# A change to a kernel

A Trainium2 kernel in raw Bass. Each change is traced through the code before it is run; then its result is given, and at the end why.

## The inputs

From the reference program:

~~~python
D_MODEL = 1024
BATCH = 1
SEQ = 2048
DEPTH = 1
CHUNK = 64
N_META = 16
PAD_FRONT = CHUNK - N_META
NORM_EPS = 1e-6
ROPE_THETA = 10000.0
NEG_INF = -1e30
ATT_HEADS = 8
ATT_KV_HEADS = 2
ATT_GROUP = ATT_HEADS // ATT_KV_HEADS
ATT_HEAD_DIM = 64
ATT_WIDTH = ATT_HEADS * ATT_HEAD_DIM
WINDOW = 128
WINDOW_CHUNKS = WINDOW // CHUNK
GLA_HEADS = 4
GLA_DK = 64
GLA_DV = 128
GLA_WIDTH = GLA_HEADS * GLA_DV
GLA_KEY_WIDTH = GLA_HEADS * GLA_DK
GLA_GATE_RANK = 16
GLA_GATE_TAU = 16.0
MIX_WIDTH = ATT_WIDTH + GLA_WIDTH
FFN_HIDDEN = ((8 * D_MODEL + 3 * 256 - 1) // (3 * 256)) * 256
ATT_KV_WIDTH = ATT_KV_HEADS * ATT_HEAD_DIM
IN_PROJ_WIDTH = SPLIT_POINTS[-1] + GLA_GATE_RANK
kernel_name = "hymba_gla_swa_sink_hybrid"
_drawn_inputs = setup_inputs
def setup_inputs(seed: int = 0) -> dict:
    key = jax.random.key(seed)
    ks = jax.random.split(key, 16)
    f32 = jnp.float32
    def nrm(k, shape, scale):
        return jax.random.normal(k, shape, f32) * scale
    def gain(k, shape):
        return 1.0 + 0.02 * jax.random.normal(k, shape, f32)
    return {
        "x": nrm(ks[0], (BATCH, SEQ, D_MODEL), 1.0),
        "meta_tokens": nrm(ks[1], (N_META, D_MODEL), 1.0),
        "mix_norm_g": gain(ks[2], (DEPTH, D_MODEL)),
        "w_in": nrm(ks[3], (DEPTH, D_MODEL, IN_PROJ_WIDTH), D_MODEL ** -0.5),
        "w_gla_gate": nrm(ks[4], (DEPTH, GLA_GATE_RANK, GLA_KEY_WIDTH), GLA_GATE_RANK ** -0.5),
        "b_gla_gate": nrm(ks[5], (DEPTH, GLA_KEY_WIDTH), 0.1),
        "attn_sinks": nrm(ks[6], (DEPTH, ATT_HEADS), 0.5),
        "attn_out_norm_g": gain(ks[7], (DEPTH, ATT_WIDTH)),
        "gla_out_norm_g": gain(ks[8], (DEPTH, GLA_WIDTH)),
        "w_out": nrm(ks[9], (DEPTH, MIX_WIDTH, D_MODEL), MIX_WIDTH ** -0.5),
        "ffn_norm_g": gain(ks[10], (DEPTH, D_MODEL)),
        "w_ffn_gate": nrm(ks[11], (DEPTH, D_MODEL, FFN_HIDDEN), D_MODEL ** -0.5),
        "w_ffn_up": nrm(ks[12], (DEPTH, D_MODEL, FFN_HIDDEN), D_MODEL ** -0.5),
        "w_ffn_down": nrm(ks[13], (DEPTH, FFN_HIDDEN, D_MODEL), FFN_HIDDEN ** -0.5),
        "final_norm_g": gain(ks[14], (D_MODEL,)),
    }
def setup_inputs(seed=0):
    import zlib
    import numpy as np
    out = dict(_drawn_inputs(seed))
    spreads = {}
    factors = {'b_gla_gate': 3.369,
     'attn_sinks': 8.0,
     'attn_out_norm_g': 4.836,
     'gla_out_norm_g': 8.0,
     'ffn_norm_g': 4.841,
     'final_norm_g': 2.868}
    for name, (base, spread) in spreads.items():
        noise = np.random.default_rng([zlib.crc32(name.encode()), seed]).standard_normal(out[name].shape)
        drawn = base * np.exp(spread * noise) if base else spread * noise
        out[name] = __import__('jax').numpy.asarray(drawn.astype(out[name].dtype))
    for name, factor in factors.items():
        out[name] = (out[name] * factor).astype(out[name].dtype)
    return out
~~~

## The kernel

This version passes the check below. Parts that the changes do not touch are left out, as marked.

~~~python
from contextlib import ExitStack
import concourse.bass as bass
from concourse import mybir
F32 = mybir.dt.float32
F32R = mybir.dt.float32r
ALU = mybir.AluOpType
ACT = mybir.ActivationFunctionType
AX = mybir.AxisListType
P = 128
D = 1024
KT = D // P
SEQ = 2048
CHUNK = 64
META = 16
TILES = SEQ // P
EPS = 1e-6
MASKED = -1e30
HEADS, KV_HEADS, HD = 8, 2, 64
GLA_HEADS, DK, DV, RANK = 4, 64, 128, 16
QK_SCALE = HD ** -0.5
HIDDEN = 2816
HT = HIDDEN // P
Z, K, V, Q, R = range(5)
WIDTH = [GLA_HEADS * DK + RANK, 2 * KV_HEADS * HD + GLA_HEADS * DK, GLA_HEADS * DV, HEADS * HD, GLA_HEADS * DV]
START = [sum(WIDTH[:g]) for g in range(5)]
# ... lines 26 to 31 stand in the diff
BLK = 512
BLOCKS = SEQ // BLK
RING = 4
DOWN_PARTS = [8, 8, HT - 16]
UNITS_GU = 2 * HT
UNITS_DOWN = 3 * KT
UNITS = KT + UNITS_GU + UNITS_DOWN
AHEAD = 2
FIRST_DOWN = KT + UNITS_GU
def n_ev(g, n):
    return n + 2 if g in (Z, K, V) else n + 1
def phase_a(nc, sbuf, psum, sem, dram):
    (x_tok, x_tiles, meta_tok, meta_feat, w_in, g_in, w_gate, sinks, consts, rope, rope_meta, mixed) = dram
    w_hi, w_lo = [None] * 5, [None] * 5
    for g in ORDER:
        w_hi[g] = sbuf(f"w_hi{g}", [P, KT, WIDTH[g]], F32R)
        w_lo[g] = sbuf(f"w_lo{g}", [P, KT, WIDTH[g]], F32R)
    x_hi = [sbuf(f"x_hi{i}", [P, KT * P], F32R) for i in range(2)]
    x_lo = [sbuf(f"x_lo{i}", [P, KT * P], F32R) for i in range(2)]
    x_raw = sbuf("x_raw", [P, KT * P], F32)
    x_half = sbuf("x_half", [P, D // 2], F32)
    kv = [sbuf(f"kv{i}", [P, 512], F32) for i in range(2)]
    vg = sbuf("vg", [P, 512], F32)
    q = sbuf("q", [P, 512], F32)
    rg = sbuf("rg", [P, 512], F32)
    qz = sbuf("qz", [P, WIDTH[Z]], F32)
    mz = sbuf("mz", [META, RANK], F32)
    work = sbuf("work", [P, 2 * 4 * KEYS + 2 * KT * P], F32)
    o = 0
    s = []
    for i in range(2):
        s.append(work[:, o:o + 4 * KEYS].rearrange("p (h k) -> p h k", h=4))
        o += 4 * KEYS
    pt = work[:, o:o + KT * P].rearrange("p (h q) -> p h q", h=KT)
    o += KT * P
    mix = work[:, o:o + KT * P]
    mix_att, mix_gla = mix[:, 0:512], mix[:, 512:1024]
    stage = [work[:, 512 * i:512 * i + 512] for i in range(STAGE)]
    tmp = sbuf("tmp", [P, 256], F32)
    q_t = sbuf("q_t", [P, 4, P], F32)
    qg_t = sbuf("qg_t", [P, 2, P], F32)
    z_t = sbuf("z_t", [32, P], F32)
    k_t = [sbuf(f"k_t{i}", [P, KEYS], F32) for i in range(2)]
    v_2 = [sbuf(f"v_2{i}", [P, KV_HEADS * HD], F32) for i in range(2)]
    mask = sbuf("mask", [P, KEYS], F32)
    rot = sbuf("rot", [P, 96], F32)
    rot_m = sbuf("rot_m", [META, 96], F32)
    state = [sbuf(f"state{i}", [P, 2, DV], F32) for i in range(2)]
    la = sbuf("la", [P, 256], F32)
    u = sbuf("u", [P, 256], F32)
    cst = sbuf("cst", [P, 2 * P + 2], F32)
    ident, later, in_chunk = cst[:, 0:P], cst[:, P:2 * P], cst[:, 2 * P:2 * P + 2]
    gate_w = sbuf("gate_w", [RANK + 1, 256], F32)
    gains = sbuf("gains", [P, KT], F32)
    snk = sbuf("snk", [P, HEADS], F32)
    nsnk = sbuf("nsnk", [P, HEADS], F32)
    stat = sbuf("stat", [P, 96], F32)
    x_ss, x_v, x_y, x_w, r_x = stat[:, 0:2], stat[:, 2:3], stat[:, 3:4], stat[:, 4:5], stat[:, 6:8]
    neg_m, n_max, sums, sink_e, r_den = (stat[:, 8 * i:8 * i + 8] for i in range(1, 6))
    m_ss, m_v, m_y, m_w, m_r = (stat[:, 48 + 8 * i:53 + 8 * i] for i in range(5))
    decay = stat[:, 88:92]
    proj = [psum(f"proj{i}", [P, 512], F32) for i in range(2)]
    t_a = psum("t_a", [P, 512], F32)
    t_b = psum("t_b", [P, 512], F32)
# ... lines 96 to 101 stand in the diff
    init = sem("init")
    w_hi_ok, w_lo_ok = sem("w_hi_ok"), sem("w_lo_ok")
    half_sq, x_hi_ok, x_lo_ok = sem("half_sq"), sem("x_hi_ok"), sem("x_lo_ok")
    x_sum, x_v_ok, x_ln, x_y_ok, x_newton = sem("x_sum"), sem("x_v_ok"), sem("x_ln"), sem("x_y_ok"), sem("x_newton")
    mm = [sem(f"mm{g}") for g in range(5)]
    ev = [sem(f"ev{g}") for g in range(5)]
    rk, rq = sem("rk"), sem("rq")
    m_pe, m_act, m_dve = sem("m_pe"), sem("m_act"), sem("m_dve")
    ta_mm, tq_mm, q_t_ok, z_t_ok, k_t_ok = sem("ta_mm"), sem("tq_mm"), sem("q_t_ok"), sem("z_t_ok"), sem("k_t_ok")
    gate_mm, l_ok, abs_ok, exp_ok, ln_ok, la_ok = (sem(n) for n in ("gate_mm", "l_ok", "abs_ok", "exp_ok", "ln_ok", "la_ok"))
    dec_mm, dec_ok, kdec_ok = sem("dec_mm"), sem("dec_ok"), sem("kdec_ok")
    sc_mm, sc_ok, max_ok, neg_ok, p_ok = (sem(n) for n in ("sc_mm", "sc_ok", "max_ok", "neg_ok", "p_ok"))
    sk_sum, sk_ok, den_ok, rden_ok = sem("sk_sum"), sem("sk_ok"), sem("den_ok"), sem("rden_ok")
    v2_ok, go = sem("v2_ok"), sem("go")
    ds_mm, st_ok = sem("ds_mm"), sem("st_ok")
    pt_mm, pt_a, pt_b, pv_mm, o_mm = sem("pt_mm"), sem("pt_a"), sem("pt_b"), sem("pv_mm"), sem("o_mm")
    rc_ok, sg_exp, sg_ln, sg_ok, silu_ok = sem("rc_ok"), sem("sg_exp"), sem("sg_ln"), sem("sg_ok"), sem("silu_ok")
# ... lines 119 to 124 stand in the diff
            for h in range(2):
                if not (isinstance(i, int) and i == 0 and h == 0):
                    sp.wait_ge(half_sq, i * 2 + h)
                src = meta_tok[:, 512 * h:512 * h + 512] if tile is None else x_tok[
                    bass.ts(tile, P), 512 * h:512 * h + 512]
                sp.dma_start(x_half[0:rows, :], src).then_inc(half_in, 16)
                if h == 0:
                    if not (isinstance(i, int) and i == 0):
                        sp.wait_ge(x_lo_ok, i)
                    if tile is None:
                        sp.dma_start(x_raw[:, 0:KT * META], meta_feat).then_inc(x_in, 16)
                    else:
# ... lines 137 to 150 stand in the diff
        def slot(t, has_rot, has_x):
            if has_rot:
                sp.wait_ge(rq, (t + 2) * 6)
                sp.dma_start(rot[:, :], rope[bass.ds(t + 2, 1)].rearrange("t p c -> p (t c)")).then_inc(rot_in, 16)
            if has_x:
                load_x(t + 4, t + 3)
        with sp.Fori(0, TILES - 4) as t:
            slot(t, True, True)
# ... lines 159 to 169 stand in the diff
            pool.dma_start(mixed[:, :, bass.ts(t, P)].rearrange("f p c -> p f c"), pt).then_inc(mixed_out, 16)
        with pool.Fori(0, TILES - 2) as t:
            store(t)
        ahead()
        store(TILES - 2)
        later()
        store(TILES - 1)
        pool.wait_ge(mixed_out, 16 * TILES)
    def scalar(act, ahead_1, ahead_2, out_step):
        act.preload_act_table_set("natural_log_exp_and_others")
        def prep_a(i, par, rows=P, first=False):
            n = KT * rows
            act.wait_ge(half_in, i * 32 + 16)
            act.activation(x_half[0:rows, :], x_half[0:rows, :], ACT.Square,
                           accum_out=x_ss[0:rows, 0:1]).then_inc(half_sq, 1)
            act.wait_ge(x_in, i * 16 + 16)
            act.activation(x_hi[par][:, 0:n], x_raw[:, 0:n], ACT.Copy).then_inc(x_hi_ok, 1)
        def prep_b(i, rows=P):
            act.wait_ge(half_in, i * 32 + 32)
            act.activation(x_half[0:rows, :], x_half[0:rows, :], ACT.Square,
                           accum_out=x_ss[0:rows, 1:2]).then_inc(half_sq, 1)
        def prep_c(i, rows=P):
            act.wait_ge(x_v_ok, i + 1)
            act.activation(x_y[0:rows, :], x_v[0:rows, :], ACT.Ln).then_inc(x_ln, 1)
            act.wait_ge(x_ln, i + 1)
            act.activation(x_y[0:rows, :], x_y[0:rows, :], ACT.Exp, scale=-0.5).then_inc(x_y_ok, 1)
        def evac(g, n, bank, out):
            act.wait_ge(mm[g], n_ev(g, n))
            act.activation(out, proj[bank][:, 0:WIDTH[g]], ACT.Copy, scale=out_scale(n)).then_inc(ev[g], 1)
# ... lines 199 to 232 stand in the diff
        act.activation(la[0:META, :], gla[0:META, 0:256], ACT.Copy).then_inc(m_act, 1)
        act.activation(u[0:META, :], gla[0:META, 0:256], ACT.Abs).then_inc(m_act, 1)
        act.wait_ge(m_act, 2)
        act.activation(u[0:META, :], u[0:META, :], ACT.Exp, scale=-1.0).then_inc(m_act, 1)
        act.wait_ge(m_act, 3)
        act.activation(u[0:META, :], u[0:META, :], ACT.Ln, bias=1.0).then_inc(m_act, 1)
        split_w(R)
        evac(V, 0, 1, vg[:, :])
        act.wait_ge(m_pe, 3)
        act.activation(u[0:META, :], gla[0:META, 0:256], ACT.Exp).then_inc(m_act, 1)
        act.wait_ge(mm[V], 1)
        act.wait_ge(x_newton, 6)
        prep_a(2, 1)
        prep_b(2)
        act.wait_ge(m_pe, 4)
        evac(R, 0, 0, rg[:, :])
        prep_c(2)
        def queries(t):
            act.wait_ge(tq_mm, t + 1)
            act.activation(q_t[:, :, :], t_b[:, :].rearrange("p (h q) -> p h q", h=4), ACT.Copy,
                           scale=QK_SCALE).then_inc(q_t_ok, 1)
        queries(0)
        def slot(t, p, has_next, has_prep):
            pn = 1 - p
            n = t + 1
            par_of["p"] = pn
            bank = [(pn + j) % 2 for j in range(5)]
            act.wait_ge(rc_ok, t + 1)
            act.activation(mix_gla, mix_gla, ACT.Exp, scale=-1.0).then_inc(sg_exp, 1)
            act.wait_ge(sg_exp, t + 1)
            act.activation(mix_gla, mix_gla, ACT.Ln, bias=1.0).then_inc(sg_ln, 1)
            if has_next:
                act.wait_ge(x_newton, (n + 2) * 3)
                act.wait_ge(ta_mm, t + 1)
                evac(Z, n, bank[0], qz[:, :])
            act.wait_ge(gate_mm, t + 1)
            act.activation(la[:, :], gla[:, 0:256], ACT.Copy).then_inc(l_ok, 1)
            act.activation(u[:, :], gla[:, 0:256], ACT.Abs).then_inc(abs_ok, 1)
            act.wait_ge(abs_ok, t + 1)
            act.activation(u[:, :], u[:, :], ACT.Exp, scale=-1.0).then_inc(exp_ok, 1)
            act.wait_ge(exp_ok, t + 1)
            act.activation(u[:, :], u[:, :], ACT.Ln, bias=1.0).then_inc(ln_ok, 1)
            act.wait_ge(sg_ln, t + 1)
            act.activation(mix_gla, mix_gla, ACT.Exp, scale=-1.0).then_inc(sg_ok, 1)
# ... lines 277 to 284 left out
            if has_next:
                evac(K, n, bank[1], kv[pn][:, :])
# ... lines 287 to 294 left out
            if has_next:
                evac(Q, n, bank[2], q[:, :])
# ... lines 297 to 301 left out
            act.activation(pt[:, 0:4, :], t_a[:, :].rearrange("p (h q) -> p h q", h=4), ACT.Copy).then_inc(pt_a, 1)
# ... lines 303 to 307 left out
            if has_next:
                evac(V, n, bank[3], vg[:, :])
# ... lines 310 to 313 left out
            act.activation(pt[:, 0:4, :], t_a[:, :].rearrange("p (h q) -> p h q", h=4), ACT.Copy).then_inc(pt_a, 1)
# ... lines 315 to 318 left out
            for h in range(GLA_HEADS):
                e = act.activation(mix_gla[:, h * DV:h * DV + DV], pair[h % 2][:, h // 2 * DV:h // 2 * DV + DV],
# ... lines 321 to 323 left out
            act.activation(work[:, 4 * KEYS:4 * KEYS + 512], mix_att, ACT.Square, accum_out=m_ss[:, 4:5]).then_inc(att_sq, 1)
            act.wait_ge(m_v_ok, (t + 1) * 2)
            act.activation(m_y, m_v, ACT.Ln).then_inc(m_ln, 1)
            act.wait_ge(m_ln, t + 1)
            act.activation(m_y, m_y, ACT.Exp, scale=-0.5).then_inc(m_y_ok, 1)
            if has_prep:
                prep_c(t + 3)
            if has_next:
                queries(n)
                act.wait_ge(mix_ok, t + 1)
                evac(R, n, bank[4], rg[:, :])
            else:
                for m in range(4, KT - 1):
                    out_step(m)
            act.wait_ge(mt_mm, t + 1)
            act.activation(pt[:, 0:4, :], t_a[:, :].rearrange("p (h q) -> p h q", h=4), ACT.Copy).then_inc(mt_a, 1)
            if has_next and not has_prep:
                ahead_2()
        slot(0, 0, True, True)
        slot(1, 1, True, True)
        with act.Fori(1, TILES // 2 - 1) as i:
            slot(i * 2, 0, True, True)
            slot(i * 2 + 1, 1, True, True)
        slot(TILES - 2, 0, True, False)
        slot(TILES - 1, 1, False, False)
    def vector(dve, ahead_1, ahead_2, out_step):
        def newton(v, y, w, out, done, base):
            dve.tensor_tensor(w, y, y, ALU.mult).then_inc(done, 1)
            dve.wait_ge(done, base + 1)
            dve.scalar_tensor_tensor(out=w, in0=w, scalar=-0.5, in1=v, op0=ALU.mult, op1=ALU.mult).then_inc(done, 1)
            dve.wait_ge(done, base + 2)
            dve.scalar_tensor_tensor(out=out, in0=w, scalar=1.5, in1=y, op0=ALU.add, op1=ALU.mult).then_inc(done, 1)
        def prep_lo(i, par, rows=P):
            n = KT * rows
            dve.wait_ge(x_hi_ok, i + 1)
            dve.tensor_tensor(x_lo[par][:, 0:n], x_raw[:, 0:n], x_hi[par][:, 0:n].bitcast(F32),
                              ALU.subtract).then_inc(x_lo_ok, 1)
        def prep_v(i, rows=P):
            dve.wait_ge(half_sq, i * 2 + 2)
            dve.tensor_tensor(x_w[0:rows, :], x_ss[0:rows, 0:1], x_ss[0:rows, 1:2], ALU.add).then_inc(x_sum, 1)
            dve.wait_ge(x_sum, i + 1)
            dve.tensor_scalar(x_v[0:rows, :], x_w[0:rows, :], 1.0 / D, EPS, ALU.mult, ALU.add).then_inc(x_v_ok, 1)
# ... lines 366 to 374 stand in the diff
                                         scalar=gains[:, k:k + 1], in1=w_hi[g][:, k, :].bitcast(F32),
                                         op0=ALU.mult, op1=ALU.subtract).then_inc(w_lo_ok, 1)
        def rotate(x, heads, table, done, base):
            rows = x.shape[0]
            xv = x.rearrange("p (h e d) -> p h e d", h=heads, e=2)
            tv = tmp[0:rows, 0:heads * HD].rearrange("p (h e d) -> p h e d", h=heads, e=2)
            half = HD // 2
            def tab(j, shape):
                tt = table[0:rows, half * j:half * j + half]
                for _ in range(len(shape) - 2):
                    tt = tt.unsqueeze(1)
                return tt.broadcast_to(shape)
            dve.tensor_tensor(tv[:, :, 0, :], xv[:, :, 1, :], tab(1, [rows, heads, half]), ALU.mult)
            dve.tensor_tensor(tv[:, :, 1, :], xv[:, :, 0, :], tab(2, [rows, heads, half]), ALU.mult).then_inc(done, 1)
            dve.wait_ge(done, base + 1)
            dve.tensor_tensor(xv, xv, tab(0, [rows, heads, 2, half]), ALU.mult).then_inc(done, 1)
            dve.wait_ge(done, base + 2)
            dve.tensor_tensor(x, x, tmp[0:rows, 0:heads * HD], ALU.add).then_inc(done, 1)
        dve.memset(z_t[:, :], 1.0).then_inc(init, 1)
        dve.memset(mask[:, :], 0.0).then_inc(init, 1)
        dve.memset(k_t[0][:, PREV:MKEY], 0.0).then_inc(init, 1)
        dve.memset(v_2[0][0:CHUNK, :], 0.0).then_inc(init, 1)
# ... lines 397 to 418 stand in the diff
        dve.tensor_copy(z_t[0:RANK, 0:META], t_a[0:RANK, META:2 * META]).then_inc(m_dve, 1)
        dve.wait_ge(ev[K], 2)
        dve.wait_ge(rot_in, 16)
        rotate(kv[0][:, 0:KV_HEADS * HD], KV_HEADS, rot, rk, 0)
        split_w(Q)
        dve.wait_ge(m_act, 4)
        dve.scalar_tensor_tensor(out=la[0:META, :], in0=la[0:META, :], scalar=0.0, in1=u[0:META, :],
                                 op0=ALU.min, op1=ALU.subtract).then_inc(m_dve, 1)
        dve.wait_ge(ev[Q], 1)
        dve.wait_ge(rk, 3)
        rotate(q[:, 0:256], 4, rot, rq, 0)
        dve.wait_ge(rq, 3)
        rotate(q[:, 256:512], 4, rot, rq, 3)
        split_w(R)
        dve.wait_ge(m_act, 5)
        dve.tensor_tensor(u[0:META, :], kv[1][0:META, 256:512], u[0:META, :], ALU.mult).then_inc(m_dve, 1)
        dve.wait_ge(m_pe, 4)
        dve.tensor_copy(state[1][:, :, :], pair[1][:, 0:256].rearrange("p (g v) -> p g v", g=2)).then_inc(st_ok, 1)
        prep_lo(2, 1)
        prep_v(2)
        prep_r(2, 1)
        def turned(t, p):
            dve.wait_ge(ta_mm, t + 1)
            dve.tensor_copy(z_t[0:RANK, :], t_a[0:RANK, 0:P]).then_inc(z_t_ok, 1)
            dve.tensor_copy(k_t[p][:, 0:P], t_a[:, 384:512])
            dve.tensor_copy(k_t[1 - p][:, PREV:MKEY], t_a[:, 384 + CHUNK:512])
            dve.tensor_scalar(qg_t[:, :, :], t_a[:, 128:384].rearrange("p (g q) -> p g q", g=2), DK ** -0.5, None,
                              ALU.mult).then_inc(k_t_ok, 1)
        turned(0, 0)
        def slot(t, p, has_next, has_prep):
            pn = 1 - p
            n = t + 1
            dve.wait_ge(ev[R], t + 1)
            if not (isinstance(t, int) and t == 0):
                dve.wait_ge(mt_mm, t)
            dve.tensor_scalar(mix_gla, rg[:, :], -80.0, None, ALU.max).then_inc(rc_ok, 1)
            def scores(half):
                dve.wait_ge(sc_mm, t * 2 + half + 1)
                if half and not (isinstance(t, int) and t == 0):
                    dve.wait_ge(att_sq, t)
                for b in range(2):
                    e = dve.tensor_tensor(s[half][:, 2 * b:2 * b + 2, :],
                                          pair[b][:, 0:2 * KEYS].rearrange("p (h k) -> p h k", h=2),
# ... lines 462 to 467 left out
                dve.tensor_tensor(neg_m[:, c], n_max[:, c], nsnk[:, c], ALU.min).then_inc(neg_ok, 1)
# ... lines 469 to 473 left out
            dve.tensor_tensor(rg[:, :], rg[:, :], mix_gla, ALU.mult).then_inc(silu_ok, 1)
            dve.tensor_copy(v_2[pn][0:CHUNK, :], kv[p][CHUNK:P, 128:256]).then_inc(v2_ok, 1)
# ... lines 476 to 479 left out
            dve.tensor_tensor(sink_e, snk[:, :], neg_m, ALU.add).then_inc(sk_sum, 1)
            dve.wait_ge(dec_ok, t * 2 + 2)
            dve.tensor_tensor(u[:, :], kv[p][:, 256:512], u[:, :], ALU.mult).then_inc(kdec_ok, 1)
            dve.memset(mask[0:CHUNK, PREV:MKEY], 0.0)
            if has_next:
                dve.wait_ge(ev[K], n_ev(K, n))
                dve.wait_ge(rot_in, (t + 2) * 16)
                rotate(kv[pn][:, 0:KV_HEADS * HD], KV_HEADS, rot, rk, n * 3)
# ... lines 488 to 494 left out
            for c in range(2):
# ... lines 496 to 499 left out
                for g in range(2):
                    e = dve.scalar_tensor_tensor(out=state[c][:, g, :], in0=state[1 - c][:, g, :],
                                                 scalar=decay[:, 2 * g + c:2 * g + c + 1],
                                                 in1=pair[c][:, g * DV:g * DV + DV], op0=ALU.mult, op1=ALU.add)
                e.then_inc(st_ok, 1)
            if has_next:
                dve.wait_ge(ev[Q], n_ev(Q, n))
# ... lines 507 to 517 left out
            dve.wait_ge(p_ok, t * 2 + 2)
            dve.wait_ge(sk_ok, t + 1)
            dve.tensor_tensor(sink_e, sink_e, sums, ALU.add).then_inc(den_ok, 1)
            dve.wait_ge(den_ok, t + 1)
            dve.reciprocal(r_den, sink_e).then_inc(rden_ok, 1)
            if has_prep:
                prep_lo(t + 3, p)
                prep_v(t + 3)
            dve.wait_ge(rden_ok, t + 1)
            dve.wait_ge(pv_mm, t * 2 + 2)
            dve.tensor_tensor(mix_att.rearrange("p (h d) -> p h d", h=HEADS),
                              att[:, :].rearrange("p (h d) -> p h d", h=HEADS),
                              r_den.unsqueeze(2).broadcast_to([P, HEADS, HD]), ALU.mult).then_inc(att_ok, 1)
            dve.wait_ge(o_sq, t + 1)
            dve.tensor_scalar(m_v[:, 0:4], m_ss[:, 0:4], 1.0 / DV, EPS, ALU.mult, ALU.add).then_inc(m_v_ok, 1)
            dve.wait_ge(att_sq, t + 1)
            dve.tensor_scalar(m_v[:, 4:5], m_ss[:, 4:5], 1.0 / (HEADS * HD), EPS, ALU.mult, ALU.add).then_inc(m_v_ok, 1)
            if has_next:
                turned(n, pn)
            dve.wait_ge(m_y_ok, t + 1)
            newton(m_v, m_y, m_w, m_r, m_newton, t * 3)
            dve.wait_ge(m_newton, t * 3 + 3)
            dve.tensor_scalar(mix_att, mix_att, m_r[:, 4:5], None, ALU.mult)
            for h in range(GLA_HEADS):
                c = slice(h * DV, h * DV + DV)
                e = dve.scalar_tensor_tensor(out=mix_gla[:, c], in0=pair[h % 2][:, h // 2 * DV:h // 2 * DV + DV],
                                             scalar=m_r[:, h:h + 1], in1=rg[:, c], op0=ALU.mult, op1=ALU.mult)
            e.then_inc(mix_ok, 1)
            if has_prep:
                prep_r(t + 3, p)
            if not has_next:
                for m in range(4, KT - 1):
                    out_step(m)
            dve.wait_ge(mt_mm, t + 1)
            dve.tensor_copy(pt[:, 4:8, :], t_b[:, :].rearrange("p (h q) -> p h q", h=4)).then_inc(mt_b, 1)
            if has_next and not has_prep:
                ahead_2()
        slot(0, 0, True, True)
        slot(1, 1, True, True)
        with dve.Fori(1, TILES // 2 - 1) as i:
            slot(i * 2, 0, True, True)
            slot(i * 2 + 1, 1, True, True)
# ... lines 560 to 567 stand in the diff
                f = slice(k * rows, k * rows + rows)
                pe.matmul(out, x_hi[par][:, f], w_hi[g][:, k, :], start=k == 0, stop=False)
                pe.matmul(out, x_lo[par][:, f], w_hi[g][:, k, :], start=False, stop=False)
                e = pe.matmul(out, x_hi[par][:, f], w_lo[g][:, k, :], start=False, stop=k == KT - 1)
            if ks[-1] == KT - 1:
                e.then_inc(mm[g], 1)
# ... lines 574 to 603 stand in the diff
                          rg[0:META, h * DV:h * DV + DV], start=True, stop=True)
        e.then_inc(m_pe, 1)
        def turn(t, p):
            pe.wait_ge(ev[Z], n_ev(Z, t))
            pe.transpose(t_a[0:RANK, 0:P], qz[:, 256:272], ident)
            for g in range(2):
                pe.transpose(t_a[:, P + g * P:2 * P + g * P], qz[:, g * P:g * P + P], ident)
            pe.wait_ge(rk, (t + 1) * 3)
            pe.transpose(t_a[:, 384:512], kv[p][:, 0:P], ident).then_inc(ta_mm, 1)
            pe.wait_ge(rq, (t + 1) * 6)
            for j in range(4):
                e = pe.transpose(t_b[:, j * P:j * P + P], q[:, j * P:j * P + P], ident)
            e.then_inc(tq_mm, 1)
        pe.wait_ge(m_dve, 8)
        turn(0, 0)
        def slot(t, p, has_next):
            pn = 1 - p
            n = t + 1
            bank = [(pn + j) % 2 for j in range(5)]
            first = isinstance(t, int) and t == 0
            if not has_next:
                pe.wait_ge(ev[V], n_ev(V, t))
                out_tile(0)
            if has_next:
                pe.wait_ge(x_lo_ok, n + 2)
                pe.wait_ge(ev[V], n_ev(V, t))
                project(Z, pn, bank[0])
            pe.wait_ge(z_t_ok, t + 1)
            pe.matmul(gla[:, 0:256], z_t[0:RANK + 1, :], gate_w[:, :], start=True, stop=True).then_inc(gate_mm, 1)
            def scores(half):
                for b in range(2):
                    r = slice(b * HD, b * HD + HD)
                    for j in range(2):
                        e = pe.matmul(pair[b][:, j * KEYS:j * KEYS + KEYS], q_t[r, 2 * half + j, :],
                                      k_t[p][r, :], start=True, stop=True)
                e.then_inc(sc_mm, 1)
            pe.wait_ge(k_t_ok, t + 1)
            pe.wait_ge(q_t_ok, t + 1)
            if first:
                pe.wait_ge(st_ok, 1)
            else:
                pe.wait_ge(mix_ok, t)
            scores(0)
            pe.wait_ge(ev[R], n_ev(R, t))
            if has_next:
                project(K, pn, bank[1])
# ... lines 650 to 658 left out
            if has_next:
                pe.wait_ge(ev[Z], n_ev(Z, n))
                project(Q, pn, bank[2])
# ... lines 662 to 682 left out
            for c in range(2):
                r = slice(c * CHUNK, c * CHUNK + CHUNK)
                for h in range(GLA_HEADS):
                    e = pe.matmul(pair[c][h % 2 * DK:h % 2 * DK + DK, h // 2 * DV:h // 2 * DV + DV],
                                  u[r, h * DK:h * DK + DK], vg[r, h * DV:h * DV + DV], start=True, stop=True)
            e.then_inc(ds_mm, 1)
            if has_next:
                pe.wait_ge(ev[K], n_ev(K, n))
                project(V, pn, bank[3])
            else:
                out_tile(3)
            def attend(half):
                pe.wait_ge(pt_a, t * 2 + half + 1)
                pe.wait_ge(pt_b, t * 2 + half + 1)
                for i in range(4):
# ... lines 698 to 701 left out
                    out = att[:, c * HD:c * HD + HD]
                    pe.matmul(out, pt[:, i, :], kv[p][:, dv], start=True, stop=False)
# ... lines 704 to 711 left out
            for h in range(GLA_HEADS):
                r = slice(h % 2 * DK, h % 2 * DK + DK)
                for c in range(2):
                    f = slice(c * CHUNK, c * CHUNK + CHUNK)
                    e = pe.matmul(pair[h % 2][f, h // 2 * DV:h // 2 * DV + DV], qg_t[r, h // 2, f],
                                  state[c][r, h // 2, :], start=True, stop=True)
            e.then_inc(o_mm, 1)
            if has_next:
                pe.wait_ge(ev[Q], n_ev(Q, n))
                project(R, pn, bank[4], range(1))
# ... lines 722 to 724 left out
            if has_next:
                project(R, pn, bank[4], range(1, 3))
                turn(n, pn)
                project(R, pn, bank[4], range(3, KT))
# ... lines 729 to 745 left out
def phase_b(nc, sbuf, psum, sem, dram, done_a):
# ... lines 747 to 781 left out
    w_hi_ok, w_lo_ok, w_used = sem("bw_hi_ok"), sem("bw_lo_ok"), sem("bw_used")
    gain_in, const_ok = sem("bgain_in"), sem("bconst_ok")
# ... lines 784 to 805 left out
    def sync(sp):
        sp.wait_ge(mm[K], n_ev(K, TILES - 1))
        sp.dma_start(gm[:, :], g_mix).then_inc(gain_in, 16)
        sp.dma_start(gf[:, :], g_ffn).then_inc(gain_in, 16)
        sp.dma_start(go[:, :], g_out).then_inc(gain_in, 16)
        def load(n, unit, slot, tiles=KT, free=True):
            if free:
                sp.wait_ge(w_lo_ok, n - (RING - 1))
            sp.dma_start(raw[slot][:, 0:tiles * P],
# ... lines 815 to 817 left out
        def rest(b, start):
            n0 = b * UNITS
            with sp.Fori(start, FIRST_DOWN // RING) as i:
                for j in range(RING):
                    load(n0 + i * RING + j, i * RING + j, j)
            with sp.Fori(0, UNITS_DOWN // 12) as i:
# ... lines 824 to 826 left out
        with sp.Fori(1, BLOCKS) as b:
            rest(b, 0)
        for m in range(1, KT, 2):
            sp.wait_ge(y_ok, (BLOCKS - 1) * KT + m + 1)
            sp.dma_start(out[m, :, bass.ts(BLOCKS - 1, BLK)], h[:, m, :]).then_inc(y_last, 16)
        sp.wait_ge(y_last, 16 * (KT // 2))
    def gpsimd(pool):
        def load_mix(b, m):
            pool.dma_start(mix_in[m % 4][:, :], mixed[m, :, bass.ts(b, BLK)]).then_inc(mix_ld[m % 4], 16)
        def load_x(b, m):
            pool.dma_start(x_in[m % 2][:, :], x_feat[m, :, bass.ts(b, BLK)]).then_inc(x_ld[m % 2], 16)
# ... lines 838 to 840 left out
        def ahead():
            pool.wait_ge(mixed_out, BLK // P * 16)
            pool.wait_ge(mm[K], n_ev(K, TILES - 1))
            for m in range(4):
                load_mix(0, m)
            for m in range(2):
                load_x(0, m)
# ... lines 848 to 850 left out
        def later():
            for m in range(2, KT):
                pool.wait_ge(h_mid, m - 1)
                load_x(0, m)
        def body(b, first, last):
            if not first:
                for m in range(2):
                    pool.wait_ge(h_mid, b * KT - 1 + m)
                    load_x(b, m)
                store_y(b - 1, 0)
                for m in range(KT):
                    if m + 1 < KT:
                        store_y(b - 1, m + 1)
                    if m + 2 < KT:
                        pool.wait_ge(h_mid, b * KT + m + 1)
                        load_x(b, m + 2)
# ... lines 867 to 877 left out
    def scalar(act):
        def split(n, slot, tiles=KT, free=True):
# ... lines 880 to 882 left out
            act.activation(wh[slot][:, 0:tiles * P], raw[slot][:, 0:tiles * P], ACT.Copy).then_inc(w_hi_ok, 1)
        def n_in(n, slot):
            return (n - slot) * (16 // RING) + 16
        def split_mix(b, m):
            act.wait_ge(mix_ld[m % 4], b * 32 + (m // 4 + 1) * 16)
            act.activation(u_hi[:, m, :], mix_in[m % 4][:, :], ACT.Copy, scale=gm[:, m:m + 1]).then_inc(mu_hi, 1)
        def root(i):
            act.wait_ge(sum_mm, i + 1)
            act.activation(rms[:, :], ps_s[:, :], ACT.Sqrt, bias=eps[:, :], scale=1.0 / D).then_inc(root_ok, 1)
# ... lines 892 to 898 left out
        def ahead_1():
            act.wait_ge(gain_in, 48)
# ... lines 901 to 905 left out
        def ahead_2():
# ... lines 907 to 909 left out
            act.wait_ge(mm[V], n_ev(V, TILES - 1))
# ... lines 911 to 919 left out
        def body(b, first, last):
# ... lines 921 to 926 left out
            for k in range(KT):
# ... lines 928 to 932 left out
                act.activation(u_hi[:, k, :], h[:, k, :], ACT.Copy, scale=gf[:, k:k + 1]).then_inc(u_hi_ok, 1)
            out_step(b, KT - 1)
            def gu(j, n, slot0, norm=None):
# ... lines 936 to 945 left out
                act.activation(a_hi[:, bass.ds(j, 1), :].rearrange("p a c -> p (a c)"), up[:, :], ACT.Copy).then_inc(a_hi_ok, 1)
# ... lines 947 to 969 left out
    def vector(dve):
        def split(n, slot, tiles=KT):
            dve.wait_ge(w_hi_ok, n + 1)
            c = slice(0, tiles * P)
            dve.tensor_tensor(wl[slot][:, c], raw[slot][:, c], wh[slot][:, c].bitcast(F32),
                              ALU.subtract).then_inc(w_lo_ok, 1)
        def split_mix(b, m):
            dve.wait_ge(mu_hi, b * KT + m + 1)
            dve.scalar_tensor_tensor(out=u_lo[:, m, :], in0=mix_in[m % 4][:, :], scalar=gm[:, m:m + 1],
                                     in1=u_hi[:, m, :].bitcast(F32), op0=ALU.mult, op1=ALU.subtract).then_inc(mu_lo, 1)
# ... lines 980 to 990 left out
        def finish(b, m):
            dve.scalar_tensor_tensor(out=h[:, m, :], in0=h[:, m, :], scalar=go[:, m:m + 1], in1=rms[:, :],
                                     op0=ALU.mult, op1=ALU.mult).then_inc(y_ok, 1)
        def ahead_1():
            dve.wait_ge(mm[K], n_ev(K, TILES - 1))
            dve.memset(ones[:, :], 1.0).then_inc(const_ok, 1)
            dve.memset(eps[:, :], EPS).then_inc(const_ok, 1)
            dve.wait_ge(gain_in, 48)
# ... lines 999 to 1002 left out
        def ahead_2():
# ... lines 1004 to 1006 left out
            dve.wait_ge(mm[V], n_ev(V, TILES - 1))
# ... lines 1008 to 1022 left out
        def body(b, first, last):
            n0 = b * UNITS
            def residual_lo(k):
                dve.wait_ge(u_hi_ok, b * KT + k + 1)
                dve.scalar_tensor_tensor(out=u_lo[:, k, :], in0=h[:, k, :], scalar=gf[:, k:k + 1],
                                         in1=u_hi[:, k, :].bitcast(F32), op0=ALU.mult,
# ... lines 1029 to 1041 left out
            def gu(j, par, n, slot0, norm=None):
# ... lines 1043 to 1050 left out
                dve.tensor_tensor(gate[:, :], ps_g[par][:, :], rms[:, :], ALU.mult).then_inc(g_ok, 1)
                dve.tensor_tensor(up[:, :], ps_u[par][:, :], rms[:, :], ALU.mult).then_inc(up_ok, 1)
                dve.wait_ge(silu_ok, jj + 1)
                dve.wait_ge(up_ok, jj + 1)
                dve.tensor_tensor(up[:, :], gate[:, :], up[:, :], ALU.mult).then_inc(prod_ok, 1)
# ... lines 1056 to 1083 left out
    def tensor(pe):
        def unit(psum_out, n, slot, moving_hi, moving_lo, tiles, k0=0, k_last=KT - 1, ready=None, used=None):
            pe.wait_ge(w_lo_ok, n + 1)
# ... lines 1087 to 1116 left out
        def body(b, first, last):
# ... lines 1118 to 1124 left out
            def gu(j, par, n, slot0, ready):
                if not (first and isinstance(j, int) and j < 2):
                    pe.wait_ge(up_ok, b * HT + j - 1)
                unit(ps_g[par][:, :], n, slot0, u_hi, u_lo, KT, ready=ready)
                if ready is not None:
                    sum_squares(acc_mid, b * KT + KT, b * 2)
                unit(ps_u[par][:, :], n + 1, slot0 + 1, u_hi, u_lo, KT)
# ... lines 1132 to 1140 left out
            for m in range(KT):
# ... lines 1142 to 1144 left out
                for j, tiles in enumerate(DOWN_PARTS):
# ... lines 1146 to 1154 left out
def build(nc, *dram):
    (x_tok, x_tiles, x_feat, meta_tok, meta_feat, w_in, g_in, w_gate, sinks, consts, rope, rope_meta,
     stream, g_mix, g_ffn, g_out, out) = dram
    mixed = nc.dram_tensor("mixed", [KT, P, SEQ], F32, kind="Internal").ap()
    with ExitStack() as sems:
        def sem(name):
            return sems.enter_context(nc.semaphore(name))
        with ExitStack() as mem:
            *phase_a_engines, done_a = phase_a(nc, lambda *a: mem.enter_context(nc.sbuf_tensor(*a)),
                                               lambda *a: mem.enter_context(nc.psum_tensor(*a)), sem,
                                               (x_tok, x_tiles, meta_tok, meta_feat, w_in, g_in, w_gate, sinks, consts,
                                                rope, rope_meta, mixed))
            sync_a, gpsimd_a, scalar_a, vector_a, tensor_a = phase_a_engines
        with ExitStack() as mem:
# ... lines 1169 to 1171 left out
            with nc.Block() as block:
                @block.sync
                def _(sp):
                    sync_a(sp)
                    sync_b(sp)
# ... lines 1177 to 1196 left out
def layouts(x, meta_tokens, mix_norm_g, w_in, w_gla_gate, b_gla_gate, attn_sinks, attn_out_norm_g, gla_out_norm_g,
# ... lines 1198 to 1210 left out
    rows = np.concatenate([att_rows, a + np.arange(vw)])
    def per_partition(v):
        return np.ascontiguousarray(v.reshape(KT, P).T)
    def units(w):
        k = w.shape[0] // P
        w = w.reshape(k, P, -1, P).transpose(2, 1, 0, 3)
        parts, at = [], 0
        for n in ([KT] if k == KT else DOWN_PARTS):
            part = np.zeros((w.shape[0], P, KT, P), w.dtype)
            part[:, :, :n] = w[:, :, at:at + n]
            parts.append(part)
            at += n
# ... lines 1223 to 1226 left out
    pos = np.arange(META + SEQ, dtype=np.float32)
# ... lines 1228 to 1234 left out
    return {
# ... lines 1236 to 1239 left out
        "meta_feat": meta_tokens.T.reshape(KT, P, META).transpose(1, 0, 2).reshape(P, KT * META),
        "w_in": w_in[0][:, order],
# ... lines 1242 to 1245 left out
        "rope": table[META:].reshape(TILES, P, -1),
        "rope_meta": table[:META],
        "stream": np.concatenate([units(w_out[0][rows]), gate_up, units(w_ffn_down[0])]),
# ... lines 1249 to 1264 left out
~~~

## The check

Each version is built for the chip and then run in the instruction-level simulator with its race detector on. The run must end, and the outputs must be finite and agree with the reference within bounds. A version can fail by a data race, a semaphore race, a deadlock, NaN or inf, wrong values, a read of memory that it has not written, or a refusal by the build. The simulator fills memory that was never written with NaN and refuses most reads of bytes that still belong to an earlier tile.

## Change 1, to the kernel above

~~~diff
--- before.py
+++ after.py
@@ -26,6 +26,7 @@
 ORDER = [Z, K, Q, V, R]
 W_ORDER = [Z, K, V, Q, R]
 STAGE = 7
+SP_SLOTS = (4, 5, 6)
 KEYS = 2 * CHUNK + CHUNK + META
 PREV, MKEY = 2 * CHUNK, 3 * CHUNK
 KEYS2 = KEYS - P
@@ -96,6 +97,7 @@
     gla = psum("gla", [P, 512], F32)
     pair = [psum(f"pair{i}", [P, 512], F32) for i in range(2)]
     att = psum("att", [P, 512], F32)
+    meta_bank = {Z: pair[0], K: pair[1], V: att}
     stage_in = [sem(f"stage_in{i}") for i in range(STAGE)]
     cst_in, gain_in = sem("cst_in"), sem("gain_in")
     x_in, half_in, rot_in = sem("x_in"), sem("half_in"), sem("rot_in")
@@ -119,6 +121,14 @@
     o_sq, att_ok, att_sq, m_v_ok, m_ln, m_y_ok, m_newton = (
         sem(n) for n in ("o_sq", "att_ok", "att_sq", "m_v_ok", "m_ln", "m_y_ok", "m_newton"))
     mix_ok, mt_mm, mt_a, mt_b, mixed_out = sem("mix_ok"), sem("mt_mm"), sem("mt_a"), sem("mt_b"), sem("mixed_out")
+    def load_weights(queue, mine, pieces):
+        for i in pieces:
+            g, k = W_ORDER[i // KT], i % KT
+            if i % STAGE in mine:
+                if i >= STAGE:
+                    queue.wait_ge(w_lo_ok, i - STAGE + 1)
+                queue.dma_start(stage[i % STAGE][:, 0:WIDTH[g]],
+                                w_in[k * P:k * P + P, START[g]:START[g] + WIDTH[g]]).then_inc(stage_in[i % STAGE], 16)
     def sync(sp):
         def load_x(i, tile):
             rows = META if tile is None else P
@@ -137,14 +147,16 @@
                         sp.dma_start(x_raw[:, :], x_tiles[bass.ds(tile, 1)].rearrange("t p k -> p (t k)")).then_inc(x_in, 16)
         sp.dma_start(gains[:, :], g_in).then_inc(gain_in, 16)
         load_x(0, None)
+        load_weights(sp, SP_SLOTS, range(STAGE))
+        load_x(1, 0)
         sp.dma_start(cst[:, :], consts).then_inc(cst_in, 16)
         sp.dma_start(gate_w[:, :], w_gate).then_inc(cst_in, 16)
         sp.dma_start(snk[:, :], sinks).then_inc(cst_in, 16)
         sp.dma_start(rot_m[:, :], rope_meta).then_inc(cst_in, 16)
         sp.dma_start(rot[:, :], rope[0]).then_inc(rot_in, 16)
-        load_x(1, 0)
-        sp.wait_ge(w_lo_ok, 2 * KT)
+        load_weights(sp, SP_SLOTS, range(STAGE, 3 * KT))
         load_x(2, 1)
+        load_weights(sp, SP_SLOTS, range(3 * KT, 5 * KT))
         sp.wait_ge(rq, 6)
         sp.dma_start(rot[:, :], rope[1]).then_inc(rot_in, 16)
         load_x(3, 2)
@@ -159,11 +171,7 @@
         for t in range(TILES - 4, TILES - 2):
             slot(t, True, t + 3 < TILES)
     def gpsimd(pool, ahead, later):
-        for i, (g, k) in enumerate((g, k) for g in W_ORDER for k in range(KT)):
-            if i >= STAGE:
-                pool.wait_ge(w_lo_ok, i - STAGE + 1)
-            pool.dma_start(stage[i % STAGE][:, 0:WIDTH[g]],
-                           w_in[k * P:k * P + P, START[g]:START[g] + WIDTH[g]]).then_inc(stage_in[i % STAGE], 16)
+        load_weights(pool, [i for i in range(STAGE) if i not in SP_SLOTS], range(5 * KT))
         def store(t):
             pool.wait_ge(mt_a, t + 1)
             pool.wait_ge(mt_b, t + 1)
@@ -199,34 +207,36 @@
         par_of = {}
         def out_scale(n):
             return r_x[:, par_of["p"]:par_of["p"] + 1]
-        def split_w(g):
+        def split_w(g, ks=range(KT)):
             i0 = W_ORDER.index(g) * KT
-            for k in range(KT):
+            for k in ks:
                 i = i0 + k
                 act.wait_ge(stage_in[i % STAGE], 16 * (i // STAGE + 1))
                 act.activation(w_hi[g][:, k, :], stage[i % STAGE][:, 0:WIDTH[g]],
                                ACT.Copy, scale=gains[:, k:k + 1]).then_inc(w_hi_ok, 1)
         act.wait_ge(gain_in, 16)
         prep_a(0, 1, META)
+        split_w(Z)
         prep_b(0, META)
-        split_w(Z)
         prep_c(0, META)
         prep_a(1, 0)
-        split_w(K)
+        split_w(K, range(4))
         prep_b(1)
         prep_c(1)
         act.wait_ge(x_newton, 3)
         act.wait_ge(mm[Z], 1)
-        act.activation(mz[:, :], proj[1][0:META, 256:272], ACT.Copy, scale=r_x[0:META, 1:2]).then_inc(ev[Z], 1)
+        act.activation(mz[:, :], meta_bank[Z][0:META, 256:272], ACT.Copy, scale=r_x[0:META, 1:2]).then_inc(ev[Z], 1)
+        split_w(K, range(4, KT))
         act.wait_ge(x_newton, 6)
         par_of["p"] = 0
         evac(Z, 0, 0, qz[:, :])
+        split_w(V, range(4))
         act.wait_ge(mm[K], 1)
-        act.activation(kv[1][0:META, :], proj[1][0:META, :], ACT.Copy, scale=r_x[0:META, 1:2]).then_inc(ev[K], 1)
-        split_w(V)
-        evac(K, 0, 0, kv[0][:, :])
+        act.activation(kv[1][0:META, :], meta_bank[K][0:META, :], ACT.Copy, scale=r_x[0:META, 1:2]).then_inc(ev[K], 1)
+        evac(K, 0, 1, kv[0][:, :])
+        split_w(V, range(4, KT))
         act.wait_ge(mm[V], 1)
-        act.activation(rg[0:META, :], proj[1][0:META, :], ACT.Copy, scale=r_x[0:META, 1:2]).then_inc(ev[V], 1)
+        act.activation(rg[0:META, :], meta_bank[V][0:META, :], ACT.Copy, scale=r_x[0:META, 1:2]).then_inc(ev[V], 1)
         split_w(Q)
         evac(Q, 0, 0, q[:, :])
         act.wait_ge(m_pe, 2)
@@ -366,9 +376,9 @@
         def prep_r(i, par, rows=P):
             dve.wait_ge(x_y_ok, i + 1)
             newton(x_v[0:rows, :], x_y[0:rows, :], x_w[0:rows, :], r_x[0:rows, par:par + 1], x_newton, i * 3)
-        def split_w(g):
+        def split_w(g, ks=range(KT)):
             i0 = W_ORDER.index(g) * KT
-            for k in range(KT):
+            for k in ks:
                 i = i0 + k
                 dve.wait_ge(w_hi_ok, i + 1)
                 dve.scalar_tensor_tensor(out=w_lo[g][:, k, :], in0=stage[i % STAGE][:, 0:WIDTH[g]],
@@ -397,22 +407,24 @@
         dve.wait_ge(init, 2)
         dve.memset(mask[0:CHUNK, CHUNK:MKEY], MASKED).then_inc(init, 1)
         dve.memset(mask[CHUNK:P, PREV:MKEY], MASKED).then_inc(init, 1)
-        dve.wait_ge(cst_in, 64)
-        dve.tensor_scalar(nsnk[:, :], snk[:, :], -1.0, None, ALU.mult).then_inc(init, 1)
         dve.wait_ge(gain_in, 16)
         prep_lo(0, 1, META)
         prep_v(0, META)
         split_w(Z)
         prep_r(0, 1, META)
         prep_lo(1, 0)
-        split_w(K)
+        split_w(K, range(4))
         prep_v(1)
         prep_r(1, 0)
+        split_w(K, range(4, KT))
+        dve.wait_ge(cst_in, 64)
+        dve.tensor_scalar(nsnk[:, :], snk[:, :], -1.0, None, ALU.mult).then_inc(init, 1)
+        split_w(V, range(4))
         dve.wait_ge(ev[K], 1)
         rotate(kv[1][0:META, 0:KV_HEADS * HD], KV_HEADS, rot_m, m_dve, 0)
         for i in range(2):
             dve.tensor_copy(v_2[i][CHUNK:CHUNK + META, :], kv[1][0:META, 128:256]).then_inc(m_dve, 1)
-        split_w(V)
+        split_w(V, range(4, KT))
         dve.wait_ge(m_pe, 1)
         for i in range(2):
             dve.tensor_copy(k_t[i][:, MKEY:KEYS], t_a[:, 0:META]).then_inc(m_dve, 1)
@@ -560,8 +572,8 @@
         slot(TILES - 2, 0, True, False)
         slot(TILES - 1, 1, False, False)
     def tensor(pe, out_tile):
-        def project(g, par, bank, ks=range(KT), rows=P, weights_at=None):
-            out = proj[bank][0:rows, 0:WIDTH[g]]
+        def project(g, par, bank, ks=range(KT), rows=P, weights_at=None, into=None):
+            out = (into or proj[bank])[0:rows, 0:WIDTH[g]]
             for k in ks:
                 if weights_at is not None:
                     pe.wait_ge(w_lo_ok, weights_at + k + 1)
@@ -574,30 +586,28 @@
         def at(g):
             return W_ORDER.index(g) * KT
         pe.wait_ge(x_lo_ok, 1)
-        project(Z, 1, 1, rows=META, weights_at=at(Z))
+        project(Z, 1, None, rows=META, weights_at=at(Z), into=meta_bank[Z])
         pe.wait_ge(x_lo_ok, 2)
         project(Z, 0, 0, weights_at=at(Z))
-        pe.wait_ge(ev[Z], 1)
-        project(K, 1, 1, rows=META, weights_at=at(K))
-        pe.wait_ge(ev[Z], 2)
-        project(K, 0, 0, weights_at=at(K))
-        pe.wait_ge(ev[K], 1)
-        project(V, 1, 1, rows=META, weights_at=at(V))
+        project(K, 1, None, rows=META, weights_at=at(K), into=meta_bank[K])
+        project(K, 0, 1, weights_at=at(K))
+        project(V, 1, None, rows=META, weights_at=at(V), into=meta_bank[V])
         pe.wait_ge(m_dve, 3)
         pe.wait_ge(cst_in, 64)
         pe.transpose(t_a[:, 0:META], kv[1][0:META, 0:P], ident[0:META, 0:META])
         pe.transpose(t_a[0:RANK, META:2 * META], mz[:, :], ident[0:META, 0:META]).then_inc(m_pe, 1)
-        pe.wait_ge(ev[K], 2)
+        pe.wait_ge(ev[Z], 2)
         project(Q, 0, 0, weights_at=at(Q))
         pe.wait_ge(m_dve, 8)
         pe.matmul(gla[0:META, 0:256], z_t[0:RANK + 1, 0:META], gate_w[:, :], start=True, stop=True).then_inc(m_pe, 1)
-        pe.wait_ge(ev[V], 1)
+        pe.wait_ge(ev[K], 2)
         project(V, 0, 1, weights_at=at(V))
         pe.wait_ge(m_dve, 9)
         pe.matmul(gla[0:META, 0:256], later[0:META, 0:META], la[0:META, :], start=True, stop=True).then_inc(m_pe, 1)
         pe.wait_ge(ev[Q], 1)
         project(R, 0, 0, weights_at=at(R))
         pe.wait_ge(m_dve, 10)
+        pe.wait_ge(ev[V], 1)
         for h in range(GLA_HEADS):
             r = slice(h % 2 * DK, h % 2 * DK + DK)
             e = pe.matmul(pair[1][r, h // 2 * DV:h // 2 * DV + DV], u[0:META, h * DK:h * DK + DK],
~~~

### Trace

1. Hunks in diff order.
 - `SP_SLOTS = (4, 5, 6)`: a new constant, a subset of the seven stage slots.
 - `meta_bank = {Z: pair[0], K: pair[1], V: att}`: the meta projections move from proj[1] into three other PSUM tensors.
 - `load_weights`: a helper that takes queue, slots and pieces, waits on w_lo_ok, and increments stage_in.
 - sync: SP loads the pieces of slots 4 to 6. load_x(1, 0) moves up, and `sp.wait_ge(w_lo_ok, 2 * KT)` goes.
 - gpsimd: the loop becomes the helper with slots 0 to 3.
 - scalar: `split_w` takes `ks`. prep_b(0) moves behind split_w(Z). K and V are split in two parts, the meta reads use meta_bank, and evac(K) uses bank 1.
 - vector: `split_w` takes `ks`, the nsnk operation moves, and K and V are split in two parts.
 - tensor: `project` gains `into`, and the ev waits are rearranged.

2. Names and operands. `load_weights` uses W_ORDER, stage, w_in and w_lo_ok, all names of phase_a or the module. `i % STAGE in mine` covers slots 0,1,2,3 on the GpSimd queue and 4,5,6 on SP, so each of the 40 pieces is loaded once. `into or proj[bank]` with bank None evaluates only `into`, provided a tensor handle is truthy, which the printed code does not settle. pair and att are [P, 512] F32 PSUM tensors of one bank each. Total PSUM is unchanged at eight tensors. Nothing here is refused by a printed rule.

3. Stage ring arithmetic. Z has KT = 8 pieces, i = 0..7, while STAGE = 7. Piece 7 therefore reuses slot 0. On the GpSimd queue its load sits behind `queue.wait_ge(w_lo_ok, i - STAGE + 1)`, that is w_lo_ok >= 1. Piece 0 must have been consumed by VectorE before piece 7 can arrive. In the first trips, pieces 0 to 3 come from GpSimd without a wait.

4. SP at the start. load_x(0, None), h = 0: no half_sq wait, then the x_half load (half_in 16), then the meta x_raw load (x_in 16). h = 1: `sp.wait_ge(half_sq, 1)`, then x_half again (half_in 32). After that come pieces 4, 5, 6 with no wait, as i < STAGE. Then load_x(1, 0), h = 0, waits for half_sq >= 2. Does the second x_half load overwrite data still being squared? ScalarE's Square writes x_half and increments half_sq on completion, so the wait at 1 covers it.

5. ScalarE at the start. `act.wait_ge(gain_in, 16)` is met. prep_a(0, 1, META): half_in >= 16, Square, half_sq = 1; x_in >= 16, Copy, x_hi_ok = 1. Next is split_w(Z), with k = 0..7:
 - k = 0..3: stage_in[0..3] >= 16, from the GpSimd queue, met.
 - k = 4..6: stage_in[4..6] >= 16, from SP after half_sq = 1, met.
 - k = 7: i = 7, stage_in[0] >= 16 * (7 // 7 + 1) = 32. This needs the second load of slot 0.
 w_hi_ok stands at 7 when ScalarE reaches that wait. prep_b(0, META), the second increment of half_sq, comes after it in program order.

6. Can VectorE give w_lo_ok = 1 meanwhile? Its order in the new text is memsets, `dve.wait_ge(gain_in, 16)`, prep_lo(0, 1, META), prep_v(0, META), split_w(Z). prep_lo waits for x_hi_ok >= 1, met, and gives x_lo_ok = 1. prep_v(0) begins with `dve.wait_ge(half_sq, i * 2 + 2)`, i.e. half_sq >= 2. half_sq is 1. VectorE stops there, before its first increment of w_lo_ok.

7. Does any other instruction raise half_sq to 2? The increments printed are the Square of prep_a and the Square of prep_b, both on ScalarE. After prep_a(0), the next in ScalarE's order is prep_b(0), behind split_w(Z). prep_a(1, 0) comes later still. The omitted parts of phase_a's start do not matter: the whole ScalarE sequence from `act.wait_ge(gain_in, 16)` to split_w(Z) is in the diff, and program order holds it since ScalarE's queue is strict FIFO by the Trainium skill's pages on PSUM and the tensor engine.

8. The cycle is therefore: ScalarE at piece 7 waits for stage_in[0] = 32; GpSimd waits for w_lo_ok >= 1 before issuing that load; VectorE waits for half_sq >= 2 before its first w_lo_ok; half_sq = 2 is behind ScalarE's wait. No timing breaks it. In the old order prep_b(0) preceded split_w(Z), so half_sq reached 2 first. SP also stalls at load_x(1, 0) for half_sq >= 2. TensorE passes x_lo_ok >= 1, then stands on `pe.wait_ge(w_lo_ok, weights_at + k + 1)` = 1 in project(Z) for the meta rows.

9. Could a race be met before the stall? Accesses before it: stage slots 0 to 6 written once each by DMA and read by ScalarE after their own semaphore; x_half ordered by half_sq and half_in; x_raw read by ScalarE and VectorE after x_in and x_hi_ok. half_in is shared by two loads, but the second issues only after half_sq = 1, which itself needs the first load's full 16, so no mixed count arises. stage aliases s, pt and mix, which nobody touches yet. No PSUM access has been made. This closes clean.

10. Remaining places, briefly.
 - meta_bank: pair[0], pair[1] and att are separate banks from proj. ScalarE reads pair[0] after mm[Z] >= 1, pair[1] after mm[K] >= 1, att after mm[V] >= 1.
 - The state matmuls into pair[1] follow `pe.wait_ge(ev[V], 1)`, and ScalarE drains pair[1] before att in its order.
 - Tile 0's K goes to proj[1] without a wait, since nothing earlier uses that bank now; Q in proj[0] waits for ev[Z] >= 2, V in proj[1] for ev[K] >= 2. evac(K, 0, 1, ...) names the same bank as project(K, 0, 1).
 - SP's load_x(2, 1) waits for half_sq >= 4 and x_lo_ok >= 2, independently of the removed w_lo_ok wait.
 None is reached in this version.

11. Weighing. The cycle of step 8 uses only printed waits, holds on every schedule, and stands before any compute of the first projection. The truthiness of the handle in step 2 is a small chance of failing earlier at build. Forecast: the run stops with ScalarE, VectorE, GpSimd, SP and TensorE waiting for ever, so a deadlock.

Verdict before the run: it deadlocks (chance of passing: 2 in 100).

### Result

The version deadlocked.

~~~text
DeadlockException: Deadlock detected!
simulate(): machine quiescent with 65 timeline(s) still parked — deadlock:
  core 0 I-2493: parked on SemWait { wait: SyncWait { sync_type: semaphore, id: 115, ant_name: Some("half_sq"), wait_mode: sem_ge_imm, wait_value: Some(2), wait_reg: None }, receive_overhead_ns: 7 }
  core 0 I-4382: parked on SemWait { wait: SyncWait { sync_type: semaphore, id: 114, ant_name: Some("w_lo_ok"), wait_mode: sem_ge_imm, wait_value: Some(1), wait_reg: None }, receive_overhead_ns: 29 }
[cut]
~~~

## Trying a fix

Step 8 found this: half_sq at 2 and w_lo_ok at 1 are its parked waits; the message is cut. `prep_b(0, META)` must precede piece 7. The same slip recurs: `load_x(2, 1)` needs half_sq 5, yet ScalarE's `prep_a(2, 1)` follows weights that SP loads afterwards.

~~~diff
--- before.py
+++ after.py
@@ -155,7 +155,6 @@
         sp.dma_start(rot_m[:, :], rope_meta).then_inc(cst_in, 16)
         sp.dma_start(rot[:, :], rope[0]).then_inc(rot_in, 16)
-        load_weights(sp, SP_SLOTS, range(STAGE, 3 * KT))
+        load_weights(sp, SP_SLOTS, range(STAGE, 5 * KT))
         load_x(2, 1)
-        load_weights(sp, SP_SLOTS, range(3 * KT, 5 * KT))
         sp.wait_ge(rq, 6)
         sp.dma_start(rot[:, :], rope[1]).then_inc(rot_in, 16)
@@ -217,6 +216,7 @@
         act.wait_ge(gain_in, 16)
         prep_a(0, 1, META)
-        split_w(Z)
+        split_w(Z, range(4))
         prep_b(0, META)
+        split_w(Z, range(4, KT))
         prep_c(0, META)
         prep_a(1, 0)
~~~

Pieces 0 to 3 need no freed slot, so half_sq reaches 2 before piece 7, and VectorE can free slot 0. SP then issues piece 39 before `load_x(2, 1)`, so `split_w(R)` ends and `prep_a(2, 1)` supplies half_sq 5. Piece order and stage_in counts are unchanged. The remaining risk is a race in the regrouped PSUM reads or in the left-out lines, neither of which the first run reached; the printed waits seem to order them. Chance of passing: 86 in 100.

The patched version failed with a data race.

~~~text
RaceCondition: Single-core race (core 0)
WRITE(stat) without proper synchronization with prior op READ(stat) which is DVE instruction #20, but this WRITE is only synchronized with DVE instructions through #19.
Prior Instruction I-2517 : DVE TensorScalarPtr wait:S[x_newton]>=2 out=[dt.float32@stat_set+7:[[96, 16], [1, 1]]] in=[dt.float32@stat_set+4:[[96, 16], [1, 1]], 1.5, dt.float32@stat_set+3:[[96, 16], [1, 1]]] op0=AluOpType.add reverse0=False op1=AluOpType.mult reverse1=False apply_transpose=False is_tensor_scalar_addr=False is_scalar_tensor_tensor=True is_tensor_tensor_scan=False negate_second_output=False  update:S[x_newton]++1
Current Instruction I-2529 : DVE TensorTensor wait:S[half_sq]>=4 out=[dt.float32@stat_set+4:[[96, 128], [1, 1]]] in=[dt.float32@stat_set:[[96, 128], [1, 1]], dt.float32@stat_set+1:[[96, 128], [1, 1]]] op=AluOpType.add  update:S[x_sum]++1
~~~

### A second try, on top of the first

The deadlock is gone; a race that it hid now shows. Prior I-2517 is the last operation of `newton` in `prep_r(0, 1, META)`, reading x_w; current I-2529 is the first operation of `prep_v(1)`, writing x_w after half_sq 4. VectorE is known to be done only through #19, the increment to x_newton 2. The whole `split_w(K)` used to give the order: its piece 15 needed w_lo_ok 9, an increment after `newton`. The change's `split_w(K, range(4))` puts only pieces 8 to 11 before `prep_b(1)`, and piece 11 needs w_lo_ok 5, before `newton`. VectorE must wait for x_newton 3. The write of x_y in ScalarE's `prep_c(1)` is ordered through x_v_ok.

~~~diff
--- before.py
+++ after.py
@@ -415,4 +415,5 @@
         prep_lo(1, 0)
         split_w(K, range(4))
+        dve.wait_ge(x_newton, 3)
         prep_v(1)
         prep_r(1, 0)
~~~

The third x_newton increment belongs to I-2517 itself, so its read of x_w ends before I-2529 writes. VectorE issued that operation earlier and nothing later is needed to finish it, so the wait closes no cycle. `prep_v(2)` already follows ScalarE's wait for x_newton 6. A later hazard in the regrouped prologue or a left-out line remains possible; the printed PSUM and weight-slot waits appear sufficient. Chance of passing: 86 in 100.

The patched version passed the check.

The check passes (the patched version was not run on a chip). The wait for `x_newton` 3 cures the race; waiting for it on ScalarE ahead of `prep_b(1)` would also order it, so "VectorE must wait" is too strict. The race was in neither place that the first try named as its remaining risk: it lies in printed VectorE lines that reuse `x_w`. "must precede piece 7" is false: VectorE's `split_w(Z)` ahead of `prep_v(0, META)` would also free slot 0. Moving all of `load_x(2, 1)` gives up its early first half; only its second half needs `half_sq` 5. No run tested that hunk alone.

## Why change 1 failed

A cycle of semaphore waits stops a program whatever the timing, so a chip would hang too (not run); the Trainium skill's page on hangs lists unsatisfiable semaphore waits as a cause. Before the change, ScalarE squared both halves of the meta rows ahead of its first weight split, which kept the ring's reuse out of the cycle.

The second fault has another rule: to the race detector, a compute instruction's write that reuses scratch must be ordered after the last read by a wait, a chain of waits or an explicit drain, even where both stand on VectorE. No run shows whether a chip would meet this race. The undivided K split had supplied that order through the weight ring.

The trace in hindsight. The forecast was right, by the real cause: steps 5 to 8 decided it, and their counts hold.

Step 10 misses a wait in "load_x(2, 1) waits for half_sq >= 4 and x_lo_ok >= 2". Its second half also waits for `half_sq` 5, given only by `prep_a(2, 1)`, after ScalarE's `split_w(R)`. SP loads the Q and R pieces of slots 4 to 6 after `load_x(2, 1)`, so ScalarE would stop at Q piece 25. That is a second deadlock, masked by the first (not run alone). The patched version lacks it: `load_x(2, 1)` comes after those loads.

Step 10 also leaves out the reuse of `x_w`, although the change divides the K split around `prep_v(1)`. The race there showed once the deadlocks were gone.

Step 2's doubt over a handle's truthiness is settled: the program was built and simulated.

To carry over. When loads through a ring of slots move to another queue or a preparation step moves past a ring's consumer, list for every wait which increment satisfies it and what that increment's engine must finish first, every half of a split load included; then check that each reuse of scratch is still ordered without the waits that moved.
